# A change to a kernel

A Trainium2 kernel in Tile. Each change is traced through the code before it is run; then its result is given, and at the end why.

## The inputs

From the reference program:

~~~python
D_MODEL = 1024
BATCH = 1
SEQ = 256
DEPTH = 2
CHUNK = 64
Q_BLOCK = 128
N_MIXERS = 2
N_RET_LAYERS = (DEPTH + 1) // 2
N_DIFF_LAYERS = DEPTH // 2
MIX_WIDTH = D_MODEL
MEM_LEN = 256
MEM_HEADS = 4
MEM_HEAD_DIM = 64
MEM_WIDTH = MEM_HEADS * MEM_HEAD_DIM
MAIN_WIDTH = MIX_WIDTH - MEM_WIDTH
RET_HEADS = 6
RET_V_DIM = MAIN_WIDTH // RET_HEADS
RET_QK_DIM = RET_V_DIM // 2
DIFF_HEADS = 6
DIFF_HEAD_DIM = MAIN_WIDTH // (2 * DIFF_HEADS)
DIFF_V_DIM = 2 * DIFF_HEAD_DIM
IN_WIDTH = 3 * MAIN_WIDTH + MEM_WIDTH
FFN_DIM = -(-8 * D_MODEL // (3 * 256)) * 256
EPS = 1e-6
DEPTH_2 = 1
N_MEM = 256
GDN_HEAD_DIM = 128
GDN_WIDTH = D_MODEL
GDN_HEADS = GDN_WIDTH // GDN_HEAD_DIM
CONV_WIDTH = 4
GLA_HEADS = 4
GLA_KEY_WIDTH = D_MODEL // 2
GLA_VAL_WIDTH = D_MODEL
GLA_KEY_DIM = GLA_KEY_WIDTH // GLA_HEADS
GLA_VAL_DIM = GLA_VAL_WIDTH // GLA_HEADS
GLA_GATE_RANK = 16
GLA_GATE_TAU = 16.0
XATTN_HEADS = 4
XATTN_HEAD_DIM = D_MODEL // XATTN_HEADS
D_FF = 4 * D_MODEL
NORM_EPS = 1e-6
def setup_inputs(seed=0):
    out = dict(first_inputs(seed))
    for name, value in second_inputs(seed + 1).items():
        if name != "x":
            out[name + "_2"] = value
    return out
def setup_inputs(seed=0):
    import zlib
    import numpy as np
    out = dict(_drawn_inputs(seed))
    spreads = {}
    factors = {'mem_norm_w': 8.0,
     'mem_q_norm_w': 8.0,
     'mem_k_norm_w': 8.0,
     'ret_gn_w': 3.988,
     'diff_q_norm_w': 5.066,
     'diff_k_norm_w': 5.361,
     'diff_lambda_q2': 8.0,
     'diff_subln_w': 5.332,
     'norm_mix_g_2': 4.913,
     'gdn_norm_g_2': 8.0,
     'gla_b_gate_2': 6.62,
     'gla_norm_g_2': 8.0,
     'norm_xattn_g_2': 8.0,
     'norm_mem_g_2': 8.0,
     'norm_mlp_g_2': 16.616,
     'norm_final_g_2': 8.102}
    for name, (base, spread) in spreads.items():
        noise = np.random.default_rng([zlib.crc32(name.encode()), seed]).standard_normal(out[name].shape)
        drawn = base * np.exp(spread * noise) if base else spread * noise
        out[name] = __import__('jax').numpy.asarray(drawn.astype(out[name].dtype))
    for name, factor in factors.items():
        out[name] = (out[name] * factor).astype(out[name].dtype)
    return out
~~~

## The kernel

This version passes the check below. Parts that the changes do not touch are left out, as marked.

~~~python
import math
from contextlib import ExitStack
import numpy as np
import concourse.bass as bass
import concourse.tile as tile
from concourse import mybir
from concourse._compat import with_exitstack
F32 = mybir.dt.float32
F32R = mybir.dt.float32r
U32 = mybir.dt.uint32
AF = mybir.ActivationFunctionType
ALU = mybir.AluOpType
AX = mybir.AxisListType
PSUM = bass.MemoryType.PSUM
P = 128
D = 1024
S = 256
EPS = 1e-6
BIG = 1e30
FFN = 2816
LAMBDA_INIT = 0.8 - 0.6 * math.exp(-0.3 * 1)
_WEIGHTS = ['w_in', 'w_out', 'w_mem_kv', 'w_gate_up', 'w_down', 'w_in_2', 'w_branch_gdn_2', 'w_branch_gla_2', 'w_out_2',
            'xattn_wq_2', 'xattn_wk_2', 'xattn_wv_2', 'xattn_wo_2', 'mlp_w1_2', 'mlp_w2_2', 'norm_final_g_2']
_OUTS = [((1, 256, 1024), 'float32')]
_COLS = {}
class _Pack:
    def __init__(self):
        self.parts, self.at = [], 0
    def put(self, name, a):
        a = np.ascontiguousarray(a, np.float32).reshape(P, -1)
        _COLS[name] = (self.at, a.shape[1])
        self.at += a.shape[1]
        self.parts.append(a)
def _pack(inputs):
    pk = _Pack()
    put = pk.put
    f = lambda n: np.asarray(inputs[n])
    col = lambda a: a.reshape(-1, P).T
    twice = lambda a: np.concatenate([a, a], -1).T
    every = lambda a: np.broadcast_to(a.reshape(1, -1), (P, a.size))
    i = np.arange(P)
    for name, n in (('attn', 'attn_norm_w'), ('ffn', 'ffn_norm_w'), ('mem', 'mem_norm_w'), ('mem2', 'norm_mem_g_2'),
                    ('mix', 'norm_mix_g_2'), ('xat', 'norm_xattn_g_2'), ('mlp', 'norm_mlp_g_2'), ('ret', 'ret_gn_w'),
                    ('sub', 'diff_subln_w'), ('gdn', 'gdn_norm_g_2'), ('gla', 'gla_norm_g_2'), ('conv', 'gdn_conv_w_2')):
        put(name, col(f(n)))
    for name, n in (('mq', 'mem_q_norm_w'), ('mk', 'mem_k_norm_w'), ('dq', 'diff_q_norm_w'), ('dk', 'diff_k_norm_w')):
        put(name, twice(f(n)))
    put('ident', np.eye(P))
    put('mhalf', np.full((P, 32), -0.5))
    _COLS['_first'] = (0, pk.at)
    put('ones', np.ones((P, P)))
    put('tri', i[:, None] <= i[None, :])
    put('btri', (i[:, None] <= i[None, :]) & (i[:, None] // 64 == i[None, :] // 64))
    put('after', i[:, None] > i[None, :])
    put('blk16', i[:, None] // 16 == np.arange(8)[None, :])
    c = np.arange(64)
    put('lv16', (i[:, None] // 32 == c[None, :] // 16) & (i[:, None] % 32 >= 16))
    s = np.arange(S)
    dist = np.abs(s[:, None] - s[None, :]).astype(np.float32)
    masked = s[None, :] // 64 > s[:, None] // 64
    md = np.where(masked, np.float32(BIG), dist)
    put('md0', md[:P, :P])
    put('md1', md[P:, :])
    put('alog', every(f('gdn_a_log_2')))
    put('dtb', every(f('gdn_dt_bias_2')))
    _COLS['_persist'] = (0, pk.at)
    put('lam', np.concatenate([every(f('diff_lambda_' + n)) for n in ('q1', 'k1', 'q2', 'k2')], 1))
    w = f('w_in_2')[0]
    gw = np.concatenate([w[:, 7184:7200], w[:, 4096:4112]], 1)
    put('gate_w', gw.reshape(8, P, 32).transpose(1, 0, 2))
    put('gate_w2', np.concatenate([f('gla_w_gate2_2')[0], f('gla_b_gate_2'), np.zeros((P - 17, 512), np.float32)], 0))
    lg = np.log(np.float32(1.0) - np.float32(2.0) ** (np.float32(-5.0) - np.arange(6, dtype=np.float32)))
    for h in range(6):
        d = np.where(masked, np.float32(0), np.exp(lg[h] * dist)).astype(np.float32).T
        put(f'dec{h}', np.concatenate([d[:P, :], d[P:, P:]], 1))
    arrays = {'x': f('x')[0]}
    for n in ('mem', 'mem_2'):
        arrays[n] = f(n)[0]
    for n, src in (('xT', 'x'), ('memT', 'mem'), ('mem_2T', 'mem_2')):
        arrays[n] = f(src)[0].T.reshape(8, P, S).transpose(1, 0, 2)
    for n in _WEIGHTS:
        arrays[n] = f(n)
    arrays['small'] = np.concatenate(pk.parts, 1)
    return {n: np.ascontiguousarray(a) for n, a in arrays.items()}
class _Lazy:
    def __init__(self, pair, n):
        self.pair, self.n, self.have = pair, n, []
    def __len__(self):
        return self.n
    def __getitem__(self, k):
        while len(self.have) <= k:
            self.have += self.pair(len(self.have) // 2)
        return self.have[k]
class _Builder:
    def __init__(self, ctx, tc, aps, names, stages):
        self.tc = tc
        self.nc = tc.nc
        self.a = dict(zip(names, aps))
        self.stages = stages
        self.n = self.np = 0
        ent = lambda name, bufs, **k: ctx.enter_context(tc.tile_pool(name=name, bufs=bufs, **k))
        self.cp = ent("const", 1)
        self.sp = ent("stream", 4)
        self.wp = ent("work", 1)
        self.tp = ent("tiny", 1)
        self.dp = ent("scratch", 2, space=bass.MemoryType.DRAM)
        self.pa = ent("acc", 4, space=PSUM)
        self.ps = ent("small", 2, space=PSUM)
        self.lo_count = 0
        self.mT2 = self.xv = self.xT = None
        self.share = 8
        self.units, self.held = 0, {}
        self.use('T', ('sm', 'pg'))
    BUFS = {'T': 14, 'G': 6, 'L': 22, 'H': 8, 'Z': 12, 'B': 4, 'V': 3}
    def t(self, tag='T', dt=F32, shape=(P, 512)):
        self.n += 1
        if tag == 'T':
            tag = self.tag
        return self.wp.tile(list(shape), dt, tag=tag, name=f"{tag}{self.n}", bufs=self.BUFS[tag])
    def big(self):
        return self.t('B', F32, (P, 1024))
    def tiny(self, w=8, tag=None):
        self.n += 1
        big = w > 8
        return self.tp.tile([P, w], F32, tag=f"tiny{tag or self.tag}{big}", name=f"tiny{self.n}", bufs=8 if big else 12 if tag else 28)
    def psum(self, shape=(P, 512)):
        self.n += 1
        self.np += 1
        tag = self.ptags[self.np % len(self.ptags)]
        return self.ps.tile(list(shape), F32, tag=tag, name=f"ps{self.n}", bufs=2)
    def use(self, tag, ptags):
        self.tag, self.ptags = tag, ptags
    def acc(self, shape=(P, 512)):
        self.n += 1
        return self.pa.tile(list(shape), F32, tag="acc", name=f"acc{self.n}")
    def c(self, name):
        o, w = _COLS[name]
        return self.const[:, o:o + w]
    def fetch(self, out, name, last=None):
        o, w = _COLS[name][0], sum(_COLS[last or name]) - _COLS[name][0]
        self.nc.sync.dma_start(out=out, in_=self.a['small'][:, o:o + w])
    def tt(self, out, a, b, op=ALU.mult, eng=None):
        return (eng or self.nc.vector).tensor_tensor(out=out, in0=a, in1=b, op=op)
    def ts(self, out, a, s1, op0=ALU.mult, s2=None, op1=None, eng=None):
        k = {} if op1 is None else {'op1': op1}
        return (eng or self.nc.vector).tensor_scalar(out=out, in0=a, scalar1=s1, scalar2=s2, op0=op0, **k)
    def stt(self, out, a, s, b, op0=ALU.mult, op1=ALU.mult):
        self.nc.vector.scalar_tensor_tensor(out=out, in0=a, scalar=s, in1=b, op0=op0, op1=op1)
    def act(self, out, in_, f, scale=1.0, bias=0.0, **k):
        self.nc.scalar.activation(out, in_, f, scale=scale, bias=bias, **k)
    def rsqrt(self, out, in_):
        n = in_.shape[-1]
        self.nc.gpsimd.tensor_tensor(out=out, in0=in_, in1=self.c('mhalf')[:, :n], op=ALU.pow)
    def later(self, ins, n):
        self.held.setdefault(self.units + n, []).append(ins.ins)
    def mm(self, out, lhsT, rhs, start=True, stop=True):
        self.nc.tensor.matmul(out, lhsT, rhs, start=start, stop=stop, skip_group_check=True)
    def tr(self, out, in_):
        self.nc.tensor.transpose(out, in_, self.ident[:in_.shape[0], :in_.shape[0]])
    def split(self, ps, tag, cols=None):
        hi = self.t(tag, F32R, (P, 2, S))
        lo = self.t(tag, F32R, (P, 2, S))
        if cols is None:
            self.nc.scalar.copy(hi, ps)
            self.tt(lo, ps, hi.bitcast(F32), ALU.subtract)
        else:
            for a in range(2):
                self.act(hi[:, a, :], ps[:, a, :], AF.Copy, scale=cols[a])
                self.stt(lo[:, a, :], ps[:, a, :], cols[a], hi[:, a, :].bitcast(F32), ALU.mult, ALU.subtract)
        return [(hi[:, a, :], lo[:, a, :]) for a in range(2)]
    def transpose_pair(self, srcs):
        ps = self.psum((P, 2, S))
        for a in range(2):
            for t in range(2):
                self.tr(ps[:, a, t * P:(t + 1) * P], srcs[a][t])
        return ps
    def to_T(self, x, n, tag, cols=None):
        out = []
        for p in range(n // 2):
            ps = self.transpose_pair([[x(t, 2 * p + a) for t in range(2)] for a in range(2)])
            out += self.split(ps, tag, None if cols is None else [cols(2 * p + a) for a in range(2)])
        return out
    def stats(self, xs):
        ssq = self.tiny()
        for t in range(2):
            for c in range(2):
                j = self.t('V')
                self.act(j, xs[t][:, c * 512:(c + 1) * 512], AF.Square, accum_out=ssq[:, 2 * t + c:2 * t + c + 1])
        ms = self.tiny(2)
        v = ssq[:, :4].rearrange("p (t c) -> p t c", c=2)
        self.tt(ms, v[:, :, 0], v[:, :, 1], ALU.add)
        self.ts(ms, ms, 1.0 / D, ALU.mult, EPS, ALU.add)
        r = self.tiny(2)
        self.rsqrt(r, ms)
        return ms, r
    def unit(self, w, k0, nk, cols):
        nc = self.nc
        W = sum(b for _, b in cols)
        self.n += 1
        n = self.n
        raw = self.sp.tile([P, 2, 512], F32, tag="raw", name=f"raw{n}", bufs=3)
        parts = [slice(0, 1), slice(1, 2)] if self.units == 0 else [slice(0, nk)]
        for k in parts:
            o = 0
            for c0, wd in cols:
                nc.sync.dma_start(out=raw[:, k, o:o + wd], in_=w[(k0 + k.start) * P:(k0 + k.stop) * P, c0:c0 + wd]
                                  .rearrange("(k p) c -> p k c", p=P))
                o += wd
        hi = self.sp.tile([P, 2, 512], F32R, tag="hi", name=f"hi{n}", bufs=4)
        lo = self.sp.tile([P, 2, 512], F32R, tag="lo", name=f"lo{n}", bufs=4)
        for k in parts:
            nc.scalar.copy(hi[:, k, :W], raw[:, k, :W])
        self.lo_count += 1
        eng = nc.gpsimd if self.lo_count % self.share == 0 else nc.vector
        for k in parts:
            last = self.tt(lo[:, k, :W], raw[:, k, :W], hi[:, k, :W].bitcast(F32), ALU.subtract, eng=eng)
        self.units += 1
        if eng is nc.vector:
            for u in [u for u in self.held if u <= self.units]:
                for i in self.held.pop(u):
                    self.tc.add_manual_dep(i, last.ins.name, mybir.DependencyInfo(
                        mybir.DependencyClass.NoSync, mybir.DependencyReason.DATA), reason="queued behind a split")
        return hi, lo
    def proj(self, hT, w, cols, order=None, meanwhile=None):
        W = sum(b for _, b in cols)
        accs = [self.acc(), self.acc()]
        n = len(hT)
        order = order or list(range(n))
        for i in range(0, n, 2):
            hT[order[i]]
            if i == 2 and meanwhile:
                meanwhile()
            hi, lo = self.unit(w, order[i], 2, cols)
            for t in range(2):
                s = slice(t * P, (t + 1) * P)
                o = accs[t][:, :W]
                for kk in range(2):
                    xh, xl = hT[order[i] + kk]
                    self.mm(o, xh[:, s], hi[:, kk, :W], start=(i + kk == 0), stop=False)
                    self.mm(o, xh[:, s], lo[:, kk, :W], start=False, stop=False)
                    self.mm(o, xl[:, s], hi[:, kk, :W], start=False, stop=(i + kk == n - 1))
        return [a[:, :W] for a in accs]
    def proj_T(self, hT, w, cols):
        W = sum(b for _, b in cols)
        accs = [self.acc((P, 2, S)) for _ in range(W // 256)]
        n = len(hT)
        for k0 in range(0, n, 2):
            hT[k0]
            hi, lo = self.unit(w, k0, 2, cols)
            fk = [(f, kk) for f in range(W // P) for kk in range(2)]
            for f, kk in (sorted(fk, key=lambda v: v[1]) if self.units == 1 else fk):
                s = slice(f * P, (f + 1) * P)
                o = accs[f // 2][:, f % 2, :]
                for _ in range(1):
                    xh, xl = hT[k0 + kk]
                    self.mm(o, hi[:, kk, s], xh, start=(k0 + kk == 0 and f % 2 == 0), stop=False)
                    self.mm(o, hi[:, kk, s], xl, start=False, stop=False)
                    self.mm(o, lo[:, kk, s], xh, start=False, stop=(k0 + kk == n - 1))
        return accs
    def col(self, name, i=0):
        o = _COLS[name][0] + i
        return self.const[:, o:o + 1]
    def setup(self):
        nc, a = self.nc, self.a
        self.x = [self.cp.tile([P, D], F32, name=f"x{t}") for t in range(2)]
        w1, w = _COLS['_first'][1], _COLS['_persist'][1]
        self.const = self.cp.tile([P, w], F32, name="constants")
        self.ident = self.c('ident')
        nc.scalar.dma_start(out=self.const[:, :w1], in_=a['small'][:, :w1])
        self.qkw = self.cp.tile([P, 3], F32, name="qkw")
        nc.vector.memset(self.qkw, 0.0)
        z = self.t('B', F32R, (P, 512))
        nc.vector.memset(z.bitcast(U32), 0)
        for _ in range(8):
            self.mm(self.acc(), z[:, :P], z)
        self.act(self.qkw, self.qkw, AF.Square)
    def setup_rest(self):
        nc, a = self.nc, self.a
        w1, w = _COLS['_first'][1], _COLS['_persist'][1]
        for t in range(2):
            nc.sync.dma_start(out=self.x[t], in_=a['x'][t * P:(t + 1) * P, :])
        nc.sync.dma_start(out=self.const[:, w1:], in_=a['small'][:, w1:w])
        for l in range(2):
            self.stt(self.qkw[:, l:l + 1], self.col('mq', l), 0.125, self.col('mk', l))
        self.stt(self.qkw[:, 2:3], self.col('dq'), 0.125, self.col('dk'))
    def scaled_T(self, src, gname, tag):
        def pair(p):
            raw = self.t('V', F32, (P, 2, S))
            self.nc.sync.dma_start(out=raw, in_=src[:, 2 * p:2 * p + 2, :])
            return self.split(raw, tag, [self.col(gname, 2 * p + a) for a in range(2)])
        return _Lazy(pair, 8)
    def mem_stats(self, ap):
        m = [self.t('B', F32, (P, D)) for _ in range(2)]
        for t in range(2):
            self.nc.sync.dma_start(out=m[t], in_=ap[t * P:(t + 1) * P, :])
        return self.stats(m)
    def head_rms(self, ps, nh, d, epsms):
        sq = self.t('V')
        self.act(sq[:, :nh * d], ps, AF.Square)
        ss = self.tiny(nh, 'N')
        self.nc.vector.tensor_reduce(out=ss, in_=sq[:, :nh * d].rearrange("p (h d) -> p h d", d=d),
                                     op=ALU.add, axis=AX.X)
        self.ts(ss, ss, 1.0 / d, ALU.mult, epsms, ALU.add)
        r = self.tiny(nh, 'N')
        self.rsqrt(r, ss)
        return r
    def bc(self, r, d):
        return r.unsqueeze(2).to_broadcast([P, r.shape[-1], d])
    def h3(self, ap, d):
        return ap.rearrange("p (h d) -> p h d", d=d)
    def mem_kv(self, l):
        accs = self.proj(self.memT, self.a['w_mem_kv'][l], [(0, 512)])
        kn = self.t()
        mv = self.t('L', F32, (P, 2, S))
        ms, rm = self.mem_r
        for t in range(2):
            r = self.head_rms(accs[t][:, :S], 4, 64, ms[:, t:t + 1])
            self.later(self.tt(self.h3(kn[:, t * S:(t + 1) * S], 64), self.h3(accs[t][:, :S], 64), self.bc(r, 64)), (4, 5)[t])
            self.act(mv[:, t, :], accs[t][:, S:], AF.Copy, scale=rm[:, t:t + 1])
        ps = self.transpose_pair([[kn[:, t * S + a * P:t * S + (a + 1) * P] for t in range(2)] for a in range(2)])
        mkT = self.t('L', F32, (P, 2, S))
        self.ts(mkT, ps, self.qkw[:, l:l + 1])
        return mkT, mv
    def mem_setup(self):
        ms, r = self.mem_stats(self.a['mem'])
        e, k = self.cp.tile([P, 2], F32, name="mem_eps"), self.cp.tile([P, 2], F32, name="mem_r")
        self.ts(e, ms, EPS)
        self.nc.vector.tensor_copy(k, r)
        self.mem_r = (e, k)
        self.memT = self.scaled_T(self.a['memT'], 'mem', 'Z')
        self.memT[7]
    def softmax_rows(self, ps, out, z, n=S):
        mx = self.tiny(2)
        self.nc.vector.tensor_reduce(out=mx, in_=ps, op=ALU.max, axis=AX.X)
        self.ts(mx, mx, -1.0)
        for a in range(2):
            self.act(out[:, a, :], ps[:, a, :], AF.Exp, bias=mx[:, a:a + 1], accum_out=z[:, a:a + 1])
    def mem_q(self, qc, epsms):
        qn = self.t('Z')
        for t in range(2):
            r = self.head_rms(qc[t], 4, 64, epsms[:, t:t + 1])
            self.later(self.tt(self.h3(qn[:, t * S:(t + 1) * S], 64), self.h3(qc[t], 64), self.bc(r, 64)), (4, 5)[t])
        return qn
    def mem_attn(self, qn, mkv):
        mkT, mv = mkv
        ps = self.transpose_pair([[qn[:, t * S + a * P:t * S + (a + 1) * P] for t in range(2)] for a in range(2)])
# ... lines 347 to 351 left out
        for t in range(2):
            lgs = [self.psum((P, 2, S)) for _ in range(2)]
            for hp in range(2):
                for b in range(2):
                    s = slice(b * 64, (b + 1) * 64)
                    self.mm(lgs[b][:, hp, :], qT[s, hp, t * P:(t + 1) * P], mkT[s, hp, :])
            for b in range(2):
# ... lines 359 to 377 left out
        ps = self.transpose_pair([[om[:, t * S + a * P:t * S + (a + 1) * P] for t in range(2)] for a in range(2)])
        return self.split(ps, 'L')
    def add_x(self, accs, c, scale=None):
        for t in range(2):
            xs = self.x[t][:, c * 512:(c + 1) * 512]
            if scale is None:
                self.tt(xs, accs[t], xs, ALU.add)
            else:
                self.stt(xs, accs[t], scale if isinstance(scale, float) else scale[:, t:t + 1], xs, ALU.mult, ALU.add)
    def out_proj(self, hT, w, scale=None, order=None, gname=None, off=0):
        self.add_x(self.proj(hT, w, [(0, 512)], order), 0, scale)
        xT = self.x_T2(gname, off) if gname else None
        self.add_x(self.proj(hT, w, [(512, 512)], order, xT and (lambda: xT[3])), 1, scale)
        return xT
    def ret_layer(self):
        nc, w = self.nc, self.a['w_in'][0]
        hT = self.scaled_T(self.a['xT'], 'attn', 'H')
        qk = []
        for cols in ([(0, 512)], [(512, 256)]):
            for ps in self.proj_T(hT, w, cols):
                e = self.t('T', F32, (P, 2, S))
                (nc.scalar.copy if len(qk) % 2 else nc.vector.tensor_copy)(e, ps)
                qk.append(e)
        self.setup_rest()
# ... lines 402 to 404 left out
        self.ts(hr, r, 0.5)
        self.stt(rv, r, 64.0 ** -0.5, r)
        dec = []
        for h in range(6):
# ... lines 409 to 412 left out
        for h in range(6):
            s = slice((h % 2) * 64, (h % 2) * 64 + 64)
            f = h // 2
            q, k = qk[f // 2][s, f % 2, :], qk[(3 + f) // 2][s, (3 + f) % 2, :]
# ... lines 417 to 433 left out
        on = {}
        for t in range(2):
            for hg in range(2):
                o = self.psum()
                for hh in range(3):
                    h = hg * 3 + hh
                    for j in range(t + 1):
                        blk = (0 if t == 0 else (P if j == 0 else S))
                        self.mm(o[:, hh * P:(hh + 1) * P], dT[h][:, blk:blk + P],
                                v[j][h // 4][:, (h % 4) * P:(h % 4 + 1) * P], start=(j == 0), stop=(j == t))
# ... lines 444 to 449 left out
        for c, wd in ((0, 512), (1, 256)):
            g = self.proj(hT, w, [(1536 + c * 512, wd)])
            for t in range(2):
                e = self.t()
                self.act(e[:, :wd], g[t], AF.Tanh, scale=hr[:, t:t + 1])
                self.stt(e[:, :wd], e[:, :wd], 1.0, g[t], ALU.add, ALU.mult)
                sg[t, c] = e
        og = [[None] * 6 for _ in range(2)]
        for t in range(2):
            for hg in range(2):
                e = on[t, hg]
                for lo, hi, c in (((0, 3, 0),) if hg == 0 else ((3, 4, 0), (4, 6, 1))):
                    d = e[:, (lo - 3 * hg) * P:(hi - 3 * hg) * P]
                    base = lo * P - c * 512
                    self.tt(d, d, sg[t, c][:, base:base + (hi - lo) * P])
                for h in range(3):
                    og[t][hg * 3 + h] = e[:, h * P:(h + 1) * P]
        oT = self.to_T(lambda t, f: og[t][f], 6, 'L', lambda f: self.col('ret', f))
        self.mkv1 = self.mem_kv(1)
        self.xT = self.out_proj(oT + omT, self.a['w_out'][0], order=[6, 7, 0, 1, 2, 3, 4, 5], gname='ffn')
    def ffn(self, l):
        nc = self.nc
        hT = self.take('ffn', 8 * l)
        wg, wd = self.a['w_gate_up'][l], self.a['w_down'][l]
        mid = []
        for c in range(11):
            pg, pu = self.proj_T(hT, wg, [(c * 256, 256), (FFN + c * 256, 256)])
            if c == 0:
                _, r = self.stats(self.x)
                R = self.row(r)
            s = self.t('T', F32, (P, 2, S))
            self.tt(s, pg, R)
            self.act(s, s, AF.Silu)
            self.tt(s, pu, s)
            mid += self.split(s, 'Z' if c < (6, 2)[l] else 'L')
        self.xT = self.out_proj(mid, wd, r, **({} if l else {'gname': 'attn', 'off': 8}))
    def take(self, gname, off=0):
        xT, self.xT = self.xT, None
        return xT or self.x_T2(gname, off)
    def row(self, r):
        ps = self.psum()
        for t in range(2):
            d = self.t()
            self.ts(d[:, :P], self.ident, r[:, t:t + 1])
            self.mm(ps[:, t * P:(t + 1) * P], self.c('ones'), d[:, :P])
        self.n += 1
        R = self.cp.tile([P, S], F32, tag="row", name=f"row{self.n}", bufs=1)
        self.nc.vector.tensor_copy(R, ps[:, :S])
        return R.unsqueeze(1).to_broadcast([P, 2, S])
    def x_T2(self, gname, off=0, xs=None):
        xs = xs or self.x
        return _Lazy(lambda p: self.split(
            self.transpose_pair([[xs[t][:, (2 * p + a) * P:(2 * p + a + 1) * P] for t in range(2)] for a in range(2)]),
            'H', [self.col(gname, off + 2 * p + a) for a in range(2)]), 8)
    def diff_layer(self):
        nc, w = self.nc, self.a['w_in'][1]
        hT = self.take('attn', 8)
        a = self.proj(hT, w, [(0, 256), (768, 256)])
        ms, r = self.stats(self.x)
        mT2 = self.mT2 = self.scaled_T(self.a['mem_2T'], 'mem2', 'Z')
        mT2[7]
        epsms = self.tiny(2)
        self.ts(epsms, ms, EPS)
        lam4 = self.t()
        self.fetch(lam4[:, :S], 'lam')
        l4 = lam4[:, :S].rearrange("p (a b d) -> p a b d", b=2, d=64)
        pr = self.t()
        p3 = pr[:, :P].rearrange("p (a d) -> p a d", d=64)
        self.tt(p3, l4[:, :, 0, :], l4[:, :, 1, :])
        ls = self.tiny(2)
        nc.vector.tensor_reduce(out=ls, in_=p3, op=ALU.add, axis=AX.X)
        self.act(ls, ls, AF.Exp)
        nlam = self.tiny(1)
        self.tt(nlam, ls[:, 1:2], ls[:, 0:1], ALU.subtract)
        self.ts(nlam, nlam, -LAMBDA_INIT, ALU.add)
        v = [[None, None] for _ in range(2)]
        aT = {}
        ez = [self.tiny(6) for _ in range(2)]
        def normalized(a):
            nrm = []
            for t in range(2):
                rr = self.head_rms(a[t], 8, 64, epsms[:, t:t + 1])
                e = self.t('Z')
                self.later(self.tt(self.h3(e, 64), self.h3(a[t], 64), self.bc(rr, 64)), (4, 5)[t])
                nrm.append(e)
            return nrm
        def scores(hp, nrm):
            qk = []
            for p in range(2):
# ... lines 539 to 541 left out
                if p == 0:
                    self.ts(e, ps, self.qkw[:, 2:3])
                else:
                    nc.scalar.copy(e, ps)
                qk.append(e)
            for t in range(2):
                n = (t + 1) * P
                md = self.c('md0' if t == 0 else 'md1')
                ps = [self.psum((P, 2, S)) for _ in range(2)]
                for b in range(2):
                    for c in range(2):
                        s = slice(c * 64, c * 64 + 64)
                        self.mm(ps[c][:, b, :n], qk[0][s, b, t * P:(t + 1) * P], qk[1][s, b, :n])
                e = [self.t('T', F32, (P, 2, S)) for _ in range(2)]
                z = [self.tiny(2) for _ in range(2)]
                for c in range(2):
                    for b in range(2):
                        slope = 2.0 ** (-8.0 * (2 * hp + b + 1) / 6)
                        self.stt(e[c][:, b, :n], md, -slope, ps[c][:, b, :n], ALU.mult, ALU.add)
                    self.softmax_rows(e[c][:, :, :n], e[c][:, :, :n], z[c], n)
                f = self.tiny(2)
                self.nc.vector.reciprocal(f, z[1])
                self.stt(f, f, nlam, z[0])
                self.stt(ez[t][:, 2 * hp:2 * hp + 2], z[0], EPS, z[0])
                pt = self.psum((P, 2, 2, P))
                for b in range(2):
                    self.stt(e[0][:, b, :n], e[1][:, b, :n], f[:, b:b + 1], e[0][:, b, :n], ALU.mult, ALU.add)
                    for j in range(t + 1):
                        self.tr(pt[:, b, j, :], e[0][:, b, j * P:(j + 1) * P])
                at = self.t('L', F32, (P, 2, 2, P))
                nc.scalar.copy(at[:, :, :t + 1, :], pt[:, :, :t + 1, :])
                aT[t, hp] = at
        def values(half):
            c = self.proj(hT, w, [(1536 + half * 512, 512)])
            for t in range(2):
                v[t][half] = self.t('G')
                wd = S if half else 512
                self.act(v[t][half][:, :wd], c[t][:, :wd], AF.Copy, scale=r[:, t:t + 1])
            return self.mem_q([c[t][:, S:] for t in range(2)], epsms) if half else None
        def outputs():
            on = {}
            for t in range(2):
                for hg in range(2):
# ... lines 585 to 590 left out
                    sq = self.t()
                    self.act(sq[:, :384], o[:, :384], AF.Square)
                    ss = self.tiny(3)
                    nc.vector.tensor_reduce(out=ss, in_=self.h3(sq[:, :384], P), op=ALU.add, axis=AX.X)
                    self.stt(ss, ss, 1.0 / P, ez[t][:, hg * 3:hg * 3 + 3], ALU.mult, ALU.add)
                    rr = self.tiny(3)
                    self.rsqrt(rr, ss)
# ... lines 598 to 624 left out
        hT = self.x_T2('mix', 0, xn)
# ... lines 626 to 633 left out
        on = []
# ... lines 635 to 677 left out
    def gates(self, hT):
        nc, a = self.nc, self.a
        par = self.const[:, _COLS['alog'][0]:_COLS['alog'][0] + 16]
        raw, sp = self.big(), self.big()
# ... lines 682 to 684 left out
        hi, lo = k8(sp[:, :256].bitcast(F32R)), k8(sp[:, 256:512].bitcast(F32R))
        nc.scalar.copy(hi, k8(raw[:, :256]))
        self.tt(lo, k8(raw[:, :256]), hi.bitcast(F32), ALU.subtract)
        ps = self.psum((P, 2, S))
# ... lines 689 to 699 left out
        g = self.tp.tile([P, 2, 8], F32, name="gdn_g")
        beta = self.tp.tile([P, 2, 8], F32, name="gdn_beta")
# ... lines 702 to 739 left out
        ps = self.psum()
# ... lines 741 to 743 left out
        self.ngc = self.tp.tile([P, 2, 8], F32, name="gdn_ngc")
        self.ts(self.ngc.rearrange("p t h -> p (t h)"), ps[:, :16], -1.0)
        self.kds = self.tp.tile([P, 8], F32, name="gdn_kds")
        self.tt(self.kds, ps[:, 16:24], self.ngc[:, 0, :], ALU.add)
        self.act(self.kds, self.kds, AF.Exp)
        self.egc = self.tp.tile([P, 8], F32, name="gdn_egc")
        self.act(self.egc, ps[:, 8:16], AF.Exp)
        gh, gl = self.tp.tile([P, 2, 8], F32R, name="gdn_gh"), self.tp.tile([P, 2, 8], F32, name="gdn_gl")
# ... lines 752 to 755 left out
        self.after, self.ones = k[:, :P], k[:, P:2 * P]
        nc.vector.tensor_copy(self.after, self.c('after'))
# ... lines 758 to 761 left out
        accs = self.proj_T(hT, w, [(kind * 1024 + g * 512, 512)])
# ... lines 763 to 775 left out
    def decays(self, g):
        E = []
# ... lines 778 to 789 left out
        ps = self.psum()
# ... lines 791 to 795 left out
    def gdn(self, g, z, E, eg1):
        nc = self.nc
        zq, zk, zv = z
        hT = lambda zz, h: zz[h // 2][:, h % 2, :]
# ... lines 800 to 827 left out
        A, LT = [], self.big()
# ... lines 829 to 857 left out
        dr = self.dp.tile([8, 8, 16, 16], F32, tag="dr", name=f"dr{self.n}")
# ... lines 859 to 862 left out
        N = sub[:64, :256].rearrange("p (k i) -> p k i", i=16)
# ... lines 864 to 877 left out
        dr2 = self.dp.tile([8, 8, 2, 16, 16], F32, tag="dr2", name=f"dr2_{self.n}")
        nc.sync.dma_start(out=dr2.rearrange("n q c i j -> (n q) (c i j)"), in_=tu[:64, :])
        cT, cU = self.t(), self.t()
        T, U = self.big(), self.big()
# ... lines 882 to 888 left out
        X = self.big()
# ... lines 890 to 892 left out
        ps = self.psum()
# ... lines 894 to 898 left out
        py, pu = self.psum(), self.psum()
# ... lines 900 to 925 left out
        ps = self.psum()
# ... lines 927 to 930 left out
        ps = self.psum()
# ... lines 932 to 934 left out
        self.act(nw, ps, AF.Copy, scale=-1.0)
        ps = self.psum()
# ... lines 937 to 940 left out
        ps = self.psum()
# ... lines 942 to 946 left out
        on = []
# ... lines 948 to 965 left out
    def gla(self, hT, w):
# ... lines 967 to 979 left out
        ge = self.tp.tile([P, 16], F32, name="gla_ge")
# ... lines 981 to 1013 left out
        mask = self.tp.tile([P, P], U32, name="gla_mask")
# ... lines 1015 to 1033 left out
        on = [[None, None] for _ in range(2)]
        st = {}
        prev = [None] * 2
        for t in range(2):
            for n in ((0,), (1, 2))[t]:
                rows = slice((n % 2) * 64, (n % 2) * 64 + 64)
                for p in range(2):
# ... lines 1041 to 1047 left out
                    else:
                        for b in range(2):
                            c = (2 * p + b) * 4 + n
                            self.stt(e[:, b, :], prev[p][:, b, :], ge[:, c:c + 1], ps[:, b, :], ALU.mult, ALU.add)
                    prev[p] = e
                    st[n + 1, p] = e
            for p in range(2):
                ps = self.psum((P, 2, S))
                for b in range(2):
                    h = 2 * p + b
                    self.mm(ps[:, b, :], A[t][:, h * P:(h + 1) * P], vh(t, h), stop=False)
                    for n in (2 * t, 2 * t + 1):
                        if n:
                            rows = slice((n % 2) * 64, (n % 2) * 64 + 64)
                            self.mm(ps[rows, b, :], qd[p][:, b, n * 64:(n + 1) * 64], st[n, p][:, b, :],
                                    start=False, stop=(n % 2 == 1))
                f = ps.rearrange("p a d -> p (a d)")
                rr = self.head_rms(f, 2, S, 128.0 * EPS)
# ... lines 1066 to 1070 left out
    def xattn_setup(self):
        self.xk = []
        self.mem2_r = self.cp.tile([P, 2], F32, name="mem2_r")
        self.nc.vector.tensor_copy(self.mem2_r, self.mem_stats(self.a['mem_2'])[1])
        self.R2 = self.row(self.mem2_r)
    def xattn_k(self, mT, c):
        for ps in self.proj_T(mT, self.a['xattn_wk_2'][0], [(c * 512, 512)]):
            e = self.t('L', F32, (P, 2, S))
            self.tt(e, ps, self.R2)
            self.xk.append(e)
    def xattn_v(self, mT):
        v = [[None, None] for _ in range(2)]
        for c in range(2):
            for t, ps in enumerate(self.proj(mT, self.a['xattn_wv_2'][0], [(c * 512, 512)])):
                v[t][c] = self.t('L')
                self.act(v[t][c], ps, AF.Copy, scale=self.mem2_r[:, t:t + 1])
        return v
    def xattn(self):
        nc, a = self.nc, self.a
        hT = self.take('xat')
        if self.mT2 is None:
            self.mT2 = self.scaled_T(a['mem_2T'], 'mem2', 'Z')
            self.xattn_setup()
            for c in range(2):
                self.xattn_k(self.mT2, c)
        if self.xv is None:
            self.xv = self.xattn_v(self.mT2)
        k = self.xk
        q = []
        for c in range(2):
            for ps in self.proj_T(hT, a['xattn_wq_2'][0], [(c * 512, 512)]):
                e = self.t('L', F32, (P, 2, S))
                nc.vector.tensor_copy(e, ps)
# ... lines 1104 to 1110 left out
        for t in range(2):
            for hp in range(2):
# ... lines 1113 to 1117 left out
                mx, z = self.tiny(2), self.tiny(2)
                nc.vector.tensor_reduce(out=mx, in_=lg, op=ALU.max, axis=AX.X)
                self.ts(mx, mx, nrs[:, t:t + 1])
                e = self.t('T', F32, (P, 2, S))
                for b in range(2):
                    self.act(e[:, b, :], lg[:, b, :], AF.Exp, scale=rs[:, t:t + 1], bias=mx[:, b:b + 1],
                             accum_out=z[:, b:b + 1])
                nc.vector.reciprocal(z, z)
                for b in range(2):
                    self.ts(e[:, b, :], e[:, b, :], z[:, b:b + 1])
                pn[t, hp] = e
        v = self.xv
        oT = []
        for h in range(4):
            ps = self.transpose_pair([[pn[t, h // 2][:, h % 2, m * P:(m + 1) * P] for t in range(2)]
                                      for m in range(2)])
            e = self.t('T', F32, (P, 2, S))
            (nc.scalar.copy if h % 2 else nc.vector.tensor_copy)(e, ps)
            o = self.psum((P, 2, S))
            for f in range(2):
                c = (2 * h + f) * P
                for m in range(2):
                    self.mm(o[:, f, :], v[m][c // 512][:, c % 512:c % 512 + P], e[:, m, :], start=(m == 0), stop=(m == 1))
            oT += self.split(o, 'Z')
        self.xT = self.out_proj(oT, a['xattn_wo_2'][0], gname='mlp')
    def mlp(self):
        nc, a = self.nc, self.a
        hT = self.take('mlp')
        mid = []
        for c in range(8):
            for p, ps in enumerate(self.proj_T(hT, a['mlp_w1_2'][0], [(c * 512, 512)])):
                tag = 'Z' if c < 3 else 'L'
                m = self.t('T', F32, (P, 2, S))
                self.ts(m, ps, 0.0, ALU.max)
                hi = self.t(tag, F32R, (P, 2, S))
                lo = self.t(tag, F32R, (P, 2, S))
                self.act(hi, m, AF.Square)
                self.tt(m, m, m)
                self.tt(lo, m, hi.bitcast(F32), ALU.subtract)
                mid += [(hi[:, b, :], lo[:, b, :]) for b in range(2)]
        _, r = self.stats(self.x)
        r2 = self.tiny(2)
        self.tt(r2, r, r)
        self.out_proj(mid, a['mlp_w2_2'][0], r2)
    def finish(self):
        nc = self.nc
        g = self.big()
        nc.gpsimd.dma_start(out=g, in_=self.a['norm_final_g_2'].unsqueeze(0).to_broadcast([P, D]))
        half = lambda ap, c: ap[:, c * 512:(c + 1) * 512]
        ssq = [self.tiny(2) for _ in range(2)]
        first = [self.t() for _ in range(2)]
        for c in range(2):
            for t in range(2):
                j = self.t('V')
                self.act(j, half(self.x[t], c), AF.Square, accum_out=ssq[t][:, c:c + 1])
                if c == 0:
                    self.tt(first[t], half(self.x[t], 0), half(g, 0))
        for t in range(2):
            ms, r = self.tiny(1), self.tiny(1)
            self.ts(ssq[t][:, 0:1], ssq[t][:, 0:1], 1.0 / D, ALU.mult, EPS, ALU.add)
            self.ts(ms, ssq[t][:, 1:2], 1.0 / D, ALU.mult, ssq[t][:, 0:1], ALU.add)
            self.rsqrt(r, ms)
            self.act(first[t], first[t], AF.Copy, scale=r)
            self.stt(half(self.x[t], 1), half(self.x[t], 1), r, half(g, 1))
            nc.scalar.dma_start(out=half(self.a['out'][0, t * P:(t + 1) * P, :], 0), in_=first[t])
            nc.sync.dma_start(out=half(self.a['out'][0, t * P:(t + 1) * P, :], 1), in_=half(self.x[t], 1))
    def run(self):
        on = lambda n: self.stages is None or n in self.stages
        self.setup()
        if on('ret'):
            self.ret_layer()
        else:
            self.setup_rest()
            if on('diff'):
                self.mem_setup()
                self.mkv1 = self.mem_kv(1)
        if on('ffn0'):
            self.ffn(0)
        if on('diff'):
            self.diff_layer()
        if on('ffn1'):
            self.ffn(1)
        if on('mix'):
            self.mixer()
        if on('xattn'):
            self.xattn()
        if on('mlp'):
            self.mlp()
        if on('final'):
            self.finish()
        else:
            for t in range(2):
                self.nc.sync.dma_start(out=self.a['out'][0, t * P:(t + 1) * P, :], in_=self.x[t])
@with_exitstack
def kernel_body(ctx: ExitStack, tc: tile.TileContext, names, *aps, stages=None):
    _Builder(ctx, tc, aps, names, stages).run()
def kernel(**inputs):
    import concourse.bacc as _bacc
    from concourse.bass_utils import run_bass_kernel_spmd as _run
    nc = _bacc.Bacc("TRN2", target_bir_lowering=False, num_devices=1)
    arrays, args, names = {}, [], []
    for name, a in _pack(inputs).items():
        names.append(name)
        arrays[f"in_{name}_dram"] = a
        args.append(nc.dram_tensor(f"in_{name}_dram", a.shape, mybir.dt.from_np(a.dtype), kind="ExternalInput").ap())
    for i, (shape, dtype) in enumerate(_OUTS):
        dt = mybir.dt.from_np(np.dtype(dtype))
        names.append('out')
        args.append(nc.dram_tensor(f"out_{i}_dram", shape, dt, kind="ExternalOutput").ap())
    with tile.TileContext(nc) as tc:
        kernel_body(tc, names, *args)
    r = _run(nc, [arrays], core_ids=[0])
    return r.results[0]["out_0_dram"]
~~~

## The check

Each version is built for the chip and then run in the instruction-level simulator with its race detector on. The run must end, and the outputs must be finite and agree with the reference within bounds. A version can fail by a data race, a semaphore race, a deadlock, NaN or inf, wrong values, a read of memory that it has not written, or a refusal by the build. The simulator fills memory that was never written with NaN and refuses most reads of bytes that still belong to an earlier tile. Tile gives a tile its slot at its first write; tiles of one tag take their slots in the order in which the code first writes them, while other ready work may be reordered; a deadlock over slots is found when the kernel is built.

## Change 1, to the kernel above

~~~diff
--- before.py
+++ after.py
@@ -82,6 +82,11 @@
         arrays[n] = f(n)
     arrays['small'] = np.concatenate(pk.parts, 1)
     return {n: np.ascontiguousarray(a) for n, a in arrays.items()}
+class _Halves(tuple):
+    def __new__(cls, hl, both):
+        self = super().__new__(cls, hl)
+        self.both = both
+        return self
 class _Lazy:
     def __init__(self, pair, n):
         self.pair, self.n, self.have = pair, n, []
@@ -109,9 +114,10 @@
         self.lo_count = 0
         self.mT2 = self.xv = self.xT = None
         self.share = 8
+        self.n2 = 0
         self.units, self.held = 0, {}
         self.use('T', ('sm', 'pg'))
-    BUFS = {'T': 14, 'G': 6, 'L': 22, 'H': 8, 'Z': 12, 'B': 4, 'V': 3}
+    BUFS = {'T': 14, 'G': 6, 'L': 22, 'H': 4, 'Z': 12, 'B': 4, 'V': 3}
     def t(self, tag='T', dt=F32, shape=(P, 512)):
         self.n += 1
         if tag == 'T':
@@ -123,10 +129,10 @@
         self.n += 1
         big = w > 8
         return self.tp.tile([P, w], F32, tag=f"tiny{tag or self.tag}{big}", name=f"tiny{self.n}", bufs=8 if big else 12 if tag else 28)
-    def psum(self, shape=(P, 512)):
+    def psum(self, shape=(P, 512), tag=None):
         self.n += 1
         self.np += 1
-        tag = self.ptags[self.np % len(self.ptags)]
+        tag = tag or self.ptags[self.np % len(self.ptags)]
         return self.ps.tile(list(shape), F32, tag=tag, name=f"ps{self.n}", bufs=2)
     def use(self, tag, ptags):
         self.tag, self.ptags = tag, ptags
@@ -158,8 +164,12 @@
     def tr(self, out, in_):
         self.nc.tensor.transpose(out, in_, self.ident[:in_.shape[0], :in_.shape[0]])
     def split(self, ps, tag, cols=None):
-        hi = self.t(tag, F32R, (P, 2, S))
-        lo = self.t(tag, F32R, (P, 2, S))
+        both = None
+        if tag == 'H':
+            both = self.t(tag, F32R, (P, 2, 2, S))
+            hi, lo = both[:, 0], both[:, 1]
+        else:
+            hi, lo = self.t(tag, F32R, (P, 2, S)), self.t(tag, F32R, (P, 2, S))
         if cols is None:
             self.nc.scalar.copy(hi, ps)
             self.tt(lo, ps, hi.bitcast(F32), ALU.subtract)
@@ -167,9 +177,9 @@
             for a in range(2):
                 self.act(hi[:, a, :], ps[:, a, :], AF.Copy, scale=cols[a])
                 self.stt(lo[:, a, :], ps[:, a, :], cols[a], hi[:, a, :].bitcast(F32), ALU.mult, ALU.subtract)
-        return [(hi[:, a, :], lo[:, a, :]) for a in range(2)]
-    def transpose_pair(self, srcs):
-        ps = self.psum((P, 2, S))
+        return [_Halves((hi[:, a, :], lo[:, a, :]), None if both is None else both[:, :, a, :]) for a in range(2)]
+    def transpose_pair(self, srcs, tag=None):
+        ps = self.psum((P, 2, S), tag)
         for a in range(2):
             for t in range(2):
                 self.tr(ps[:, a, t * P:(t + 1) * P], srcs[a][t])
@@ -257,6 +267,30 @@
                     self.mm(o, hi[:, kk, s], xl, start=False, stop=False)
                     self.mm(o, lo[:, kk, s], xh, start=False, stop=(k0 + kk == n - 1))
         return accs
+    def acc2(self):
+        self.n += 1
+        self.n2 += 1
+        if self.n2 % 3:
+            return self.pa.tile([P, 2, S], F32, tag="acc", name=f"acc{self.n}")
+        return self.ps.tile([P, 2, S], F32, tag="pg", name=f"acc{self.n}", bufs=2)
+    def proj_T2(self, hT, w, cols):
+        W = sum(b for _, b in cols)
+        accs = [self.acc2() for _ in range(W // P)]
+        n = len(hT)
+        for k0 in range(0, n, 2):
+            hT[k0]
+            hi, lo = self.unit(w, k0, 2, cols)
+            for f in range(W // P):
+                s = slice(f * P, (f + 1) * P)
+                for kk in range(2):
+                    x = hT[k0 + kk]
+                    self.mm(accs[f], hi[:, kk, s], x.both, start=(k0 + kk == 0), stop=False)
+                    self.mm(accs[f][:, 0, :], lo[:, kk, s], x[0], start=False, stop=(k0 + kk == n - 1))
+        return accs
+    def halves(self, out, accs):
+        for a in range(2):
+            self.nc.scalar.copy(out[:, a, :], accs[a][:, 1, :])
+            self.tt(out[:, a, :], accs[a][:, 0, :], out[:, a, :], ALU.add)
     def col(self, name, i=0):
         o = _COLS[name][0] + i
         return self.const[:, o:o + 1]
@@ -473,21 +507,24 @@
         wg, wd = self.a['w_gate_up'][l], self.a['w_down'][l]
         mid = []
         for c in range(11):
-            pg, pu = self.proj_T(hT, wg, [(c * 256, 256), (FFN + c * 256, 256)])
+            accs = self.proj_T2(hT, wg, [(c * 256, 256), (FFN + c * 256, 256)])
             if c == 0:
                 _, r = self.stats(self.x)
                 R = self.row(r)
             s = self.t('T', F32, (P, 2, S))
-            self.tt(s, pg, R)
+            self.halves(s, accs[:2])
+            u = self.t('T', F32, (P, 2, S))
+            self.tt(s, s, R)
+            self.halves(u, accs[2:])
             self.act(s, s, AF.Silu)
-            self.tt(s, pu, s)
+            self.tt(s, u, s)
             mid += self.split(s, 'Z' if c < (6, 2)[l] else 'L')
         self.xT = self.out_proj(mid, wd, r, **({} if l else {'gname': 'attn', 'off': 8}))
     def take(self, gname, off=0):
         xT, self.xT = self.xT, None
         return xT or self.x_T2(gname, off)
     def row(self, r):
-        ps = self.psum()
+        ps = self.psum(tag='sm')
         for t in range(2):
             d = self.t()
             self.ts(d[:, :P], self.ident, r[:, t:t + 1])
@@ -499,7 +536,8 @@
     def x_T2(self, gname, off=0, xs=None):
         xs = xs or self.x
         return _Lazy(lambda p: self.split(
-            self.transpose_pair([[xs[t][:, (2 * p + a) * P:(2 * p + a + 1) * P] for t in range(2)] for a in range(2)]),
+            self.transpose_pair([[xs[t][:, (2 * p + a) * P:(2 * p + a + 1) * P] for t in range(2)] for a in range(2)],
+                                'sm' if gname in ('ffn', 'mlp') else None),
             'H', [self.col(gname, off + 2 * p + a) for a in range(2)]), 8)
     def diff_layer(self):
         nc, w = self.nc, self.a['w_in'][1]
@@ -1145,14 +1183,15 @@
         hT = self.take('mlp')
         mid = []
         for c in range(8):
-            for p, ps in enumerate(self.proj_T(hT, a['mlp_w1_2'][0], [(c * 512, 512)])):
+            accs = self.proj_T2(hT, a['mlp_w1_2'][0], [(c * 512, 512)])
+            for p in range(2):
                 tag = 'Z' if c < 3 else 'L'
                 m = self.t('T', F32, (P, 2, S))
-                self.ts(m, ps, 0.0, ALU.max)
+                self.halves(m, accs[2 * p:2 * p + 2])
+                self.stt(m, m, 0.0, m, ALU.max, ALU.mult)
                 hi = self.t(tag, F32R, (P, 2, S))
                 lo = self.t(tag, F32R, (P, 2, S))
-                self.act(hi, m, AF.Square)
-                self.tt(m, m, m)
+                nc.scalar.copy(hi, m)
                 self.tt(lo, m, hi.bitcast(F32), ALU.subtract)
                 mid += [(hi[:, b, :], lo[:, b, :]) for b in range(2)]
         _, r = self.stats(self.x)
~~~

### Trace

**Step 1, the diff in order.**
- `_Halves`: a two-element tuple with an extra attribute `both`.
- `n2 = 0`: a counter. `BUFS['H']`: 8 to 4.
- `psum(shape, tag=None)`: the PSUM tag may be forced.
- `split`: under `'H'` one tile (P,2,2,S) replaces two of (P,2,S); the result becomes `_Halves`.
- `transpose_pair(srcs, tag)`: passes the tag on.
- `acc2`, `proj_T2`, `halves`: one PSUM bank per 128 output features; `acc` and `pg` are shared.
- `ffn`: uses `proj_T2`, with an added T tile `u`.
- `row`: bank from `sm`. `x_T2`: `sm` for `ffn` and `mlp`.
- `mlp`: `proj_T2`, relu-square by one `stt`, `hi` by copy.

**Step 2, `_Halves`.** Does construction or unpacking fail? `__new__` is overridden and `__init__` is not, so the inherited `__init__` accepts the second argument. A tuple subclass without `__slots__` takes the attribute. `xh, xl = hT[...]` in `proj` and `proj_T` still unpacks two elements, and `oT + omT` still joins lists.

**Step 3, layout of `both`.** `both` is [P, hl, a, S], so `hi = both[:, 0]` is [P,2,S] at offset 0 and `lo` is at offset 512. `both[:, :, a, :]` is [P,2,256] with step 512 from a·256: xh for feature block a, then xl for the same block. In `split`, `hi[:, a, :]` gets the scaled copy and `lo[:, a, :]` the difference, so both blocks are written before a matmul reads them. `both` is None for other tags. `proj_T2` is called only with `take('ffn', ...)` and `take('mlp')`. `take` returns `x_T2`, whose tag is `'H'`, or `self.xT`; the printed `out_proj` fills that from `x_T2` as well. `scaled_T(..., 'H')` in `ret_layer` goes through `proj` and `proj_T` and needs only the pair.

**Step 4, H slots.** One lazy hT has four pairs. Formerly it took 4·2 = 8 slots of 2 KiB; now it takes 4 slots of 4 KiB. Both come to 16 KiB per partition. In `out_proj`, `xT[3]` takes two slots, after the preceding hT's last reader in code. In `ffn`, hT is last read at c=10, before `out_proj` makes the next one. Whether an omitted line takes an H tile directly is not visible; the verdict does not rest on it.

**Step 5, the matmuls of `proj_T2`.** The first trip has k0=0, f=0, kk=0: `start=True` writes all 512 fp32 columns of a one-bank tile: columns 0–255 are hi·xh and 256–511 hi·xl. The next matmul, `accs[f][:, 0, :]` with `start=False`, adds lo·xh on columns 0–255, whose written bits were just set. The Trainium skill's PSUM page states that `first_mm` clears a bank's bits and that a matmul without it adds where the bit is set. At kk=1 and k0=2, 4, 6 everything has `start=False` and adds. Each f has its own bank, so f=1's start cannot clear f=0's bits. The same three products as before are formed. N = 512 equals the moving limit and one bank; output and moving shapes are both [P,2,256].

Does reading columns 256–511 without a `stop` on them fail? `stop` does not change the stored data, since the skill's PSUM page reports no observable effect of `last_mm`, and `mm` passes `skip_group_check=True`. The printed `gla` also reads rows 0–63 at t=0 whose only matmul has `stop=False`, because n=0 is skipped, and that version passes.

**Step 6, PSUM slots.** There are `acc` 4, `sm` 2, `pg` 2: all 8 banks. `acc2` takes `pg` when n2 is a multiple of 3.
- l=0, c=0 (n2 1–4): acc, acc, pg, acc.
- c=1 (5–8): acc, pg, acc, acc.
- c=2 (9–12): pg, acc, acc, pg.
- c=10 (41–44): acc, pg, acc, acc.
- l=1, c=0 (45–48): pg, acc, acc, pg.
- mlp c=0 (89–92): acc, pg, acc, acc.

At most three acc and two pg are live in one call.

Could hT's lazy transposes or `row` need a `pg` slot while two are held? At l=1, c=0 this would be fatal: pairs 2 and 3 are formed at k0=4 and 6 while accs are open, and `row` runs before `halves`. The tag is forced to `'sm'` in both places. The open accs never use `sm`, and each transpose tile is freed by its `split`.

Across calls, c=1's third bank needs a slot from c=0, freed by c=0's `halves`. Those depend only on c=0's matmuls, R and T slots, so code order is a workable schedule. At the end of `ffn`, `x_T2('attn')` may draw `pg`; all `pg` accs have been read by then. The `xat` and `mix` transposes do not run inside a `proj_T2`.

**Step 7, held edges.** `later` counts units. `proj_T2` still calls `unit` once per k0, four per call, so unit numbers and the `lo_count % share` choice are unchanged. The printed `mem_kv(1)` is followed by an `out_proj` of eight units, which passes targets +4 and +5 and reaches a vector-engine split before `ffn`. Its held accs do not extend into `proj_T2`.

**Step 8, `halves`.** ScalarE copies `accs[a][:, 1, :]` to `out[:, a, :]`, then VectorE adds `accs[a][:, 0, :]`. The add reads the copy's output, so Tile orders the pair, and bank access by the two engines is serialised too. VectorE has one PSUM input, within the limit. `out` is fully written over a=0 and 1 before later use.

**Step 9, `ffn` arithmetic.** Columns 0–255 of the unit are gate and 256–511 are up, so `accs[:2]` is gate and `accs[2:]` up. s = gate·R, Silu, then u·s; up's r is still applied by `out_proj(mid, wd, r)`. The T first-write order is two `d` tiles, s, u, matching the code. At most a handful of 14 slots are live.

**Step 10, `mlp` arithmetic.** `stt(m, m, 0.0, m, max, mult)` gives max(m,0)·m, the squared relu. `hi` is its F32R copy and `lo` the remainder m − hi, the same split as before. Features a=0,1 of p map to `accs[2p+a]`, the former `accs[f//2][:, f%2]`.

**Step 11, `row` from `xattn_setup`.** It now always uses `sm`. Its caller in `diff_layer` is left out; the printed function holds no other PSUM tile while `row` runs, and the tile is freed by the copy to R.

**Step 12, weighing.** No printed line yields a fault. The riskiest new access is the open `pg` accumulators of l=1, c=0, both slots held while transposes and `row` need PSUM; the forced `'sm'` closes it. Next is the accumulation into half a bank, closed by one start per bank covering all 512 columns. Residual doubt is over omitted users of H, `row` or `pg`. The forecast is a pass.

Verdict before the run: it passes the check (chance of passing: 83 in 100).

### Result

The version passed the check. It also gave the right result on a Trainium2 chip.

## Why change 1 passed

A near version deadlocked:

~~~text
DeadlockException: Deadlock detected!
Tile ps685_4581 (needed by I-4582, InstMatmult from kernel.py::165) is waiting for a slot of tag 'pg' of pool 'small' (bufs=2); all of that tag's slots are held by acc679_4531, acc682_4534.
Tile hi712_4740 (needed by I-4742, InstTensorCopy from kernel.py::222) is waiting for a slot of tag 'hi' of pool 'stream' (bufs=4); all of that tag's slots are held by hi687_4594, hi690_4627, hi710_4694, hi711_4717.
Tile acc709_4690 (needed by I-4710, InstMatmult from kernel.py::163) is waiting for a slot of tag 'acc' of pool 'acc' (bufs=4); all of that tag's slots are held by acc680_4532, acc681_4533, acc706_4687, acc707_4688.
[cut]
~~~

From that version to this one:

~~~diff
--- before.py
+++ after.py
@@ -130,8 +130,8 @@
         big = w > 8
         return self.tp.tile([P, w], F32, tag=f"tiny{tag or self.tag}{big}", name=f"tiny{self.n}", bufs=8 if big else 12 if tag else 28)
-    def psum(self, shape=(P, 512)):
+    def psum(self, shape=(P, 512), tag=None):
         self.n += 1
         self.np += 1
-        tag = self.ptags[self.np % len(self.ptags)]
+        tag = tag or self.ptags[self.np % len(self.ptags)]
         return self.ps.tile(list(shape), F32, tag=tag, name=f"ps{self.n}", bufs=2)
     def use(self, tag, ptags):
@@ -179,6 +179,6 @@
                 self.stt(lo[:, a, :], ps[:, a, :], cols[a], hi[:, a, :].bitcast(F32), ALU.mult, ALU.subtract)
         return [_Halves((hi[:, a, :], lo[:, a, :]), None if both is None else both[:, :, a, :]) for a in range(2)]
-    def transpose_pair(self, srcs):
-        ps = self.psum((P, 2, S))
+    def transpose_pair(self, srcs, tag=None):
+        ps = self.psum((P, 2, S), tag)
         for a in range(2):
             for t in range(2):
@@ -525,5 +525,5 @@
         return xT or self.x_T2(gname, off)
     def row(self, r):
-        ps = self.psum()
+        ps = self.psum(tag='sm')
         for t in range(2):
             d = self.t()
@@ -537,5 +537,6 @@
         xs = xs or self.x
         return _Lazy(lambda p: self.split(
-            self.transpose_pair([[xs[t][:, (2 * p + a) * P:(2 * p + a + 1) * P] for t in range(2)] for a in range(2)]),
+            self.transpose_pair([[xs[t][:, (2 * p + a) * P:(2 * p + a + 1) * P] for t in range(2)] for a in range(2)],
+                                'sm' if gname in ('ffn', 'mlp') else None),
             'H', [self.col(gname, off + 2 * p + a) for a in range(2)]), 8)
     def diff_layer(self):
~~~

The risky place is `ffn(1)` at c=0. `acc2` gives every third accumulator tag `pg`; l=0 draws 44, so draws 45 to 48 are pg, acc, acc, pg. Both `pg` slots are then held by accumulators that cannot be read until all four k0 trips have run, and the trips at k0=4 and 6 call `hT[k0]`, which needs a transpose bank first. `'sm' if gname in ('ffn', 'mlp') else None` gives that bank a tag no open accumulator uses.

The near version lacked this. Its message fits id by id: acc679 and acc682 hold `pg`, acc680 and acc681 hold `acc`. Counting the name counter on, units 683 and 684 follow, then ps685: pair 2 at k0=4, waiting for `pg`. hi687 and hi690 are the units of k0=4 and 6, and acc709 belongs to c=1, stuck behind. The cycle is certain: ps685 waits for `halves`, which waits for matmuls that need ps685's split.

`row` stands before `halves` in the code too; under a two-tag alternation its bank, two draws after ps685, would also be `pg`. The first `halves` does not read R, though, so it could run earlier and free acc679; whether `psum(tag='sm')` is needed by itself was not run and is not shown. The rule, slots per tag freed only after a tile's last access, here the read in `halves`, fits the message and the code. The near version never reached a chip; this one ran right on one.

The trace in hindsight. Step 6 decided it. It listed draws 45 to 48 as "pg, acc, acc, pg", put pairs 2 and 3 at k0=4 and 6, noted that `row` runs before `halves`, and closed all three with the forced `'sm'`. The near version's ids confirm the bank order and that pair 2 met held banks. Its word "fatal" holds for the lazy transposes; for `row` it is not shown, because `self.halves(s, accs[:2])` does not wait for R and can free a `pg` slot. Steps 4 and 11 left omitted users of H and of `row` open; the pass settles those for the build and simulator, and the chip run for its result.

To carry over. When accumulators are moved into a PSUM tag that other helpers rotate through, list the slots held per tag at each call and check that every tile drawn before those accumulators are read, such as lazily formed transposes, comes from a tag of which they do not hold all slots.
